# A change to a kernel

A Trainium2 kernel in raw Bass. Each change is traced through the code before it is run; then its result is given, and at the end why.

## The inputs

From the reference program:

~~~python
D_MODEL = 1024
BATCH = 1
SEQ = 512
DEPTH = 1
HEAD_DIM = 64
A_HEADS = 8
A_KV = 2
A_GROUP = A_HEADS // A_KV
A_WINDOW = 128
B_HEADS = 8
B_KV = 2
B_GROUP = B_HEADS // B_KV
CMP_LEN = 32
CMP_STRIDE = 16
CMP_HIDDEN = 256
SLC_LEN = 64
SLC_TOPK = 16
B_WINDOW = 512
Q_BLOCK = 128
REL_BUCKETS = 32
REL_MAX_EXACT = 16
REL_MAX_DIST = 128
PEER_HEADS = 8
PEER_KEYS = 128
PEER_EXPERTS = PEER_KEYS * PEER_KEYS
PEER_QDIM = 256
PEER_HALF = PEER_QDIM // 2
PEER_TOPK = 16
PEER_CHUNK = 128
PLE_DIM = 256
EPS = 1e-6
A_QW = A_HEADS * HEAD_DIM
A_KVW = A_KV * HEAD_DIM
B_QW = B_HEADS * HEAD_DIM
B_KVW = B_KV * HEAD_DIM
IN_SPLIT_SIZES = (A_QW, A_KVW, A_KVW, B_QW, B_KVW, B_KVW, B_KVW, B_KVW, B_KVW, B_KVW, 3 * B_HEADS, 2 * D_MODEL)
IN_COLS = sum(IN_SPLIT_SIZES)
kernel_name = "hybrid_swa_nsa_peer_block"
_drawn_inputs = setup_inputs
def setup_inputs(seed: int = 0) -> dict:
    key = jax.random.key(seed)
    ks = jax.random.split(key, 32)
    f32 = jnp.float32
    def nrm(k, shape, scale):
        return jax.random.normal(k, shape, f32) * scale
    L, D = DEPTH, D_MODEL
    return {
        'x': nrm(ks[0], (BATCH, SEQ, D), 1.0),
        'p': nrm(ks[1], (DEPTH, BATCH, SEQ, PLE_DIM), 1.0),
        'g_mix': 1.0 + nrm(ks[2], (L, D), 0.05),
        'w_in': nrm(ks[3], (L, D, IN_COLS), D ** -0.5),
        'a_sink': nrm(ks[4], (L, A_KV, A_GROUP), 0.5),
        'rel_bias': nrm(ks[5], (REL_BUCKETS, A_HEADS + B_HEADS), 0.5),
        'cmp_pos': nrm(ks[6], (L, CMP_LEN, HEAD_DIM), 0.1),
        'cmp_k_w1': nrm(ks[7], (L, CMP_LEN * HEAD_DIM, CMP_HIDDEN), (CMP_LEN * HEAD_DIM) ** -0.5),
        'cmp_k_w2': nrm(ks[8], (L, CMP_HIDDEN, HEAD_DIM), CMP_HIDDEN ** -0.5),
        'cmp_v_w1': nrm(ks[9], (L, CMP_LEN * HEAD_DIM, CMP_HIDDEN), (CMP_LEN * HEAD_DIM) ** -0.5),
        'cmp_v_w2': nrm(ks[10], (L, CMP_HIDDEN, HEAD_DIM), CMP_HIDDEN ** -0.5),
        'w_up_a': nrm(ks[11], (L, A_QW, D), A_QW ** -0.5),
        'w_up_b': nrm(ks[12], (L, B_QW, D), B_QW ** -0.5),
        'w_o': nrm(ks[13], (L, D, D), D ** -0.5),
        'g_ffn': 1.0 + nrm(ks[14], (L, D), 0.05),
        'peer_wq': nrm(ks[15], (L, D, PEER_HEADS * PEER_QDIM), D ** -0.5),
        'peer_k1': nrm(ks[16], (L, PEER_KEYS, PEER_HALF), PEER_HALF ** -0.5),
        'peer_k2': nrm(ks[17], (L, PEER_KEYS, PEER_HALF), PEER_HALF ** -0.5),
        'peer_u': nrm(ks[18], (L, PEER_EXPERTS, D), D ** -0.5),
        'peer_v': nrm(ks[19], (L, PEER_EXPERTS, D), 0.5),
        'g_ple': 1.0 + nrm(ks[20], (L, D), 0.05),
        'w_ple_gate': nrm(ks[21], (L, D, D), D ** -0.5),
        'w_ple': nrm(ks[22], (L, PLE_DIM, D), PLE_DIM ** -0.5),
        'g_final': 1.0 + nrm(ks[23], (D,), 0.05),
    }
def setup_inputs(seed=0):
    import zlib
    import numpy as np
    out = dict(_drawn_inputs(seed))
    spreads = {}
    factors = {'a_sink': 6.374, 'g_ple': 6.548}
    for name, (base, spread) in spreads.items():
        noise = np.random.default_rng([zlib.crc32(name.encode()), seed]).standard_normal(out[name].shape)
        drawn = base * np.exp(spread * noise) if base else spread * noise
        out[name] = __import__('jax').numpy.asarray(drawn.astype(out[name].dtype))
    for name, factor in factors.items():
        out[name] = (out[name] * factor).astype(out[name].dtype)
    return out
~~~

## The kernel

This version passes the check below. Parts that the changes do not touch are left out, as marked.

~~~python
import math
from contextlib import ExitStack
import numpy as np
import concourse.bass as bass
from concourse import mybir
D = 1024
S = 512
P = 128
TILES = S // P
KC = D // P
HALF = 512
DH = 64
# ... lines 13 to 16 left out
CMP_LEN, CMP_STRIDE, CMP_HID = 32, 16, 256
NCMP = S // CMP_STRIDE - CMP_LEN // CMP_STRIDE + 1
LPAIR = CMP_LEN // 2
PK = 128
PH = 8
TK = 16
COLS = PH * TK
PLE = 256
EPS = 1e-6
NEG = -1e30
# ... lines 27 to 53 left out
SLOTS = 8
NG = 2
DT = (TILES - NG) * P
CHUNKS = PK
SRING = 4
WGRP = 4
# ... lines 60 to 67 stand in the diff
DOT_OF_STEP = [-(-TOP_SPAN * s // TOP_UNITS) + 2 for s in range(TOP_UNITS)]
CHAINS = 6
LATE = 4
HT = 2 * P
# ... lines 72 to 85 left out
def build(nc, a, out):
    f32, i32, u32 = mybir.dt.float32, mybir.dt.int32, mybir.dt.uint32
    ALU, ACT, AX = mybir.AluOpType, mybir.ActivationFunctionType, mybir.AxisListType
    V, T, A, G = nc.vector, nc.tensor, nc.scalar, nc.gpsimd
    ctx = ExitStack()
    with ctx:
        def sb(name, shape, dt=f32):
            return ctx.enter_context(nc.sbuf_tensor(name, shape, dt))
        def sem(name):
            return ctx.enter_context(nc.semaphore(name))
        ident = sb("ident", [P, P])
        iota = sb("iota", [P, P])
        small = sb("small", [P, 8 + 8 + CMP_LEN + 8 + 256 + 256])
        gmix, gple = small[:, 0:8], small[:, 8:16]
        posT = small[:, 16:48]
        sink = small[:, 48:56]
        w2 = small[:, 56:312].rearrange("p (v h d) -> p v h d", v=2, h=2)
        pkeys = small[:, 312:568].rearrange("p (h n) -> p h n", h=2)
        eidx = sb("eidx", [P, NG * COLS], i32)
        gate = sb("gate", [P, NG * COLS])
        stat = sb("stat", [P, 64])
        dots = sb("dots", [P, NG, COLS])
        wts = sb("wts", [P, NG, COLS])
        relb = sb("relb", [BUCKETS + 1, 2 * HEADS])
        epsc = sb("epsc", [P, 1])
        candno = sb("candno", [P, NCAND])
        late_gelu = sb("late_gelu", [P, LATE, DT])
        ARENA = 50176
        ar = sb("arena", [P, ARENA])
        def place(start, shape, dt=None):
            n = int(np.prod(shape))
            assert start + n <= ARENA, (start, shape)
            v = ar[:, start:start + n]
            if dt is not None:
                v = v.bitcast(dt)
            if len(shape) == 2:
                v = v.rearrange("p (a b) -> p a b", a=shape[0])
            if len(shape) == 3:
                v = v.rearrange("p (a b c) -> p a b c", a=shape[0], b=shape[1])
            return v, start + n
# ... lines 126 to 131 left out
        stream, end = place(SRG, [SRING, D])
        assert end == ARENA
        early, _ = place(SL, [TILES, D])
        slots = [place(SL + i * D, [D])[0] for i in range(SLOTS - 2)] + [xs[:, t, :] for t in range(NG, TILES)]
# ... lines 136 to 143 stand in the diff
        at = 0
        hT, at = place(at, [KC, S])
# ... lines 146 to 167 left out
        mixed, _ = place(0, [CHUNKS, DT])
# ... lines 169 to 195 left out
        h2T1, h2e = place(H2, [KC, HT])
        assert h2e == SL
        tops, ra = place(120 * DT - 1808, [PH, TK])
        posu, ra = place(ra, [PH, TK], u32)
        posf, ra = place(ra, [PH, TK])
        esel, ra = place(ra, [PH, TK])
        gdif, ra = place(ra, [TILES, COLS])
        gsum, ra = place(ra, [PH])
        grec, ra = place(ra, [PH])
        first, ra = place(ra, [2, COLS])
# ... lines 206 to 211 stand in the diff
        assert ha == XS + NG * D
        wpg, ta = place(0, [KC, D])
        wple, ta = place(ta, [2, D])
        pT, ta = place(ta, [2, S])
        gfin, ta = place(ta, [D])
        tT, ta = place(ta, [2, KC, P])
        tsig, ta = place(ta, [2, D])
        tjunk, ta = place(ta, [D])
        assert ta <= 68 * DT
        hot, hot_end = place(cme, [S + P])
        assert hot_end <= SL
        hot = hot[0:BUCKETS + 1, :]
        psum = ctx.enter_context(nc.psum_tensor("psum", [P, 8, HALF], f32))
# ... lines 225 to 237 stand in the diff
        consts_loaded = sem("consts_loaded")
        rel_loaded = sem("rel_loaded")
# ... lines 240 to 288 left out
        matches_found = sem("matches_found")
        matches_numbered = sem("matches_numbered")
# ... lines 291 to 296 stand in the diff
        rows_back = sem("rows_back")
        stream_loaded = [sem(f"stream_loaded{i}") for i in range(SRING)]
        split_ready = sem("split_ready")
        dense_gates_ready = sem("dense_gates_ready")
        picks_turned = sem("picks_turned")
        picks_out = sem("picks_out")
        dense_scores = sem("dense_scores")
        dense_gelu = sem("dense_gelu")
        hot1_ready = sem("hot1_ready")
# ... lines 306 to 308 left out
        mix_applied = sem("mix_applied")
        mix_copied = sem("mix_copied")
# ... lines 311 to 330 left out
        SWA, SLC, WIN, CMP = range(4)
# ... lines 332 to 398 left out
        def _(sp):
# ... lines 400 to 404 left out
            for b in range(NBLK):
# ... lines 406 to 420 left out
                if b == B_WQ0 + RING:
                    sp.wait_ge(wo_added, 2 * NG)
                    for t in range(NG):
                        sp.dma_start(xdram[t, :, :], xs[:, t, :]).then_inc(rows_stashed, 16)
                if b == B_WQ1 + RING - 1:
                    sp.wait_ge(wo_added, 2 * TILES)
                    for t in range(NG, TILES):
                        sp.dma_start(xdram[t, :, :], xs[:, t, :]).then_inc(rows_stashed, 16)
            for i in range(2 * CHUNKS):
# ... lines 430 to 435 left out
                if i == CHUNKS + SRING - 1:
                    sp.wait_ge(mix_made, WG)
                    for t in range(NG):
                        sp.dma_start(xs[:, t, :], xdram[t, :, :]).then_inc(rows_back, 16)
                if i == CHUNKS + FIRST_TAIL:
                    sp.wait_ge(row_used, low_slots)
# ... lines 442 to 464 left out
        def _(pool):
            G.memset(epsc[:, :], EPS).then_inc(pool_consts_set, 1)
            G.iota(iota[:, :], pattern=[[1, P]], base=0, channel_multiplier=0,
                   allow_small_or_imprecise_dtypes=True).then_inc(pool_consts_set, 1)
            G.memset(ident[:, :], 0.0).then_inc(pool_consts_set, 1)
            G.memset(cmask, 0.0).then_inc(pool_consts_set, 1)
            pool.wait_ge(pool_consts_set, 4)
            G.affine_select(out=ident[:, :], in_=ident[:, :], compare_op=ALU.not_equal, fill=1.0, base=0,
                            pattern=[[-1, P]], channel_multiplier=1).then_inc(pool_consts_set, 1)
            G.affine_select(out=cmask, in_=cmask, compare_op=ALU.is_ge, fill=NEG, base=-(CMP_LEN - 1),
                            pattern=[[P, TILES], [-CMP_STRIDE, NCMP]], channel_multiplier=1).then_inc(pool_consts_set, 1)
            for i, (n, rh, br) in enumerate(BATCH):
                w = NCMP if br == CMP else P * len(key_tiles(n, br))
                pool.wait_ge(scale_ready, i + 1)
                for r in range(REP):
# ... lines 480 to 487 stand in the diff
                    pool.wait_ge(experts_known, 1)
                if n == 4 * 8:
                    pool.wait_ge(experts_known, 2)
                if n == COLS // 2:
                    pool.wait_ge(experts_known, 3)
                if n == COLS:
                    pool.wait_ge(experts_known, 4)
# ... lines 495 to 507 stand in the diff
                    pool.wait_ge(experts_known, 3)
                if t == 2:
# ... lines 510 to 513 left out
                G.tensor_copy(idxf, idxu[t % 2]).then_inc(numbers_step, 1)
                pool.wait_ge(numbers_step, steps + 1)
                i4 = idxf.rearrange("p (h s) k -> p h s k", s=2)
                G.tensor_scalar(i4[:, :, 0, :], i4[:, :, 0, :], float(PK), None, ALU.mult).then_inc(numbers_step, 1)
                pool.wait_ge(numbers_step, steps + 2)
                off = 0
                for a0, na, b0, b1 in LOW_RUNS + HIGH_RUNS:
                    nb = b1 - b0
                    d = cidx[:, :, off:off + na * nb].rearrange("p h (x y) -> p h x y", x=na)
                    last = G.tensor_tensor(d, i4[:, :, 0, a0:a0 + na].unsqueeze(3).broadcast_to([P, PH, na, nb]),
                                           i4[:, :, 1, b0:b1].unsqueeze(2).broadcast_to([P, PH, na, nb]), ALU.add)
                    off += na * nb
                last.then_inc(numbers_made, 1)
            def number_matches(t, c):
                h0, h1, k0, n = chain(c)
                eq = matches(t, c)
                pool.wait_ge(numbers_made, t)
                pool.wait_ge(matches_found, CHAINS * (t - 1) + c + 1)
# ... lines 532 to 545 stand in the diff
                        apply_late(FIRST_MIX + step - 1)
                        if step == WG:
                            for c in range(FIRST_MIX + WG, CHUNKS):
                                apply_late(c)
                for t in range(1, TILES):
                    step = FIRST_STEP[t]
                    after_low, after_high = [DOT_OF_STEP[step + x] + SLOTS for x in (2, 3)]
                    if n == (SLOTS - 1 if t == 1 else DOT_OF_STEP[step - 1] + SLOTS):
# ... lines 554 to 559 left out
        def _(act):
            nac = [0]
            def after(ins):
                nac[0] += 1
                ins.then_inc(act_step, 1)
                act.wait_ge(act_step, nac[0])
# ... lines 566 to 568 left out
            def first_root(t):
                A.activation(stat[:, 4 + t:5 + t], stat[:, t:t + 1], ACT.Sqrt, scale=1.0 / D,
                             bias=epsc[:, :]).then_inc(rms_ready, 1)
# ... lines 572 to 582 left out
            for k in range(KC):
                act.wait_ge(rows_turned, k + 1)
                A.activation(hT[:, k, :], ps[k][:, :], ACT.Copy, scale=gmix[:, k:k + 1]).then_inc(hT_ready, 1)
            for j in range(11):
                act.wait_ge(proj_ready, j + 1)
                q = j < 4 or 5 <= j < 9
                A.activation(qk[:, j, :], ps[j % 8], ACT.Copy, scale=SCALE if q else 1.0).then_inc(proj_out, 1)
            for t in range(TILES):
                act.wait_ge(proj_ready, ZT + t + 1)
                A.activation(vn[:, t, :], ps[(ZT + t) % 8][:, 0:NAT_COLS], ACT.Copy).then_inc(proj_out, 1)
# ... lines 593 to 601 left out
            def pt_evac(i):
                n, rh, br = BATCH[i]
                rowsn = NCMP if br == CMP else P
                for q in range(PAIRS[i], PAIRS[i + 1]):
                    if q % 2 == 0:
# ... lines 607 to 609 left out
                        A.activation(pts[0:rowsn, q % 4, :], ps[5 + q % 2][0:rowsn, :], ACT.Copy).then_inc(turned_out_act, 1)
            for i in range(len(BATCH) + 2):
                if i >= 2:
                    pt_evac(i - 2)
                if i < len(BATCH):
# ... lines 615 to 619 left out
                    for r in range(REP):
                        last = A.activation(sw[:, i % 3, r, 0:w], sw[:, i % 3, r, 0:w], ACT.Exp,
                                            bias=nm[:, i, r:r + 1], accum_out=den[:, i, r:r + 1])
# ... lines 623 to 632 left out
            def peer_norm(t0, t1):
                for t in range(t0, t1):
                    act.wait_ge(wo_added, 2 * t + 2)
                    norm_rows(t, 8, hn)
                    A.activation(stat[:, 12 + t:13 + t], stat[:, 8 + t:9 + t], ACT.Sqrt, scale=1.0 / D,
                                 bias=epsc[:, :]).then_inc(rms_ready, 1)
            def turned_evac(h2T, h):
                for b in range(4):
                    act.wait_ge(rows_turned, KC + 4 * h + b + 1)
                    A.activation(h2T[:, 2 * b:2 * b + 2, :], ps[4 * h + b].rearrange("p (a b) -> p a b", a=2),
                                 ACT.Copy).then_inc(hT_ready, 1)
            def query_evac(h, p):
                act.wait_ge(query_ready, PH * h + p + 1)
                A.activation(qT[:, 2 * p:2 * p + 2, :], ps[4 + p % 2].rearrange("p (a b) -> p a b", a=2),
                             ACT.Copy).then_inc(query_out, 1)
            def score_evac(h, p):
                act.wait_ge(keyscores_ready, PH * h + p + 1)
                for t in range(2):
                    A.activation(s12[2 * h + t][:, 2 * p:2 * p + 2, :],
                                 ps[6 + p % 2][:, t * 2 * PK:(t + 1) * 2 * PK].rearrange("p (a b) -> p a b", a=2),
                                 ACT.Copy).then_inc(keyscores_out, 1)
# ... lines 654 to 659 left out
            def gate_exp(t):
                act.wait_ge(gate_args_ready, t + 1)
                A.activation(gdif[:, t, :], gdif[:, t, :], ACT.Exp).then_inc(gate_exps_ready, 1)
            def tail_norm(o):
                t = ORDER[o]
                act.wait_ge(sum_out, o + 1)
                A.activation(tjunk, xs[:, t, :], ACT.Square, accum_out=stat[:, 16 + t:17 + t]).then_inc(tail_rms, 1)
                act.wait_ge(tail_rms, 2 * o + 1)
                A.activation(stat[:, 32 + t:33 + t], stat[:, 16 + t:17 + t], ACT.Sqrt, scale=1.0 / D, bias=epsc[:, :]).then_inc(tail_rms, 1)
            def tail_gate(o):
                t = ORDER[o]
                act.wait_ge(tail_rrms, o + 1)
                for c in range(2):
                    act.wait_ge(tail_gate_made, 2 * o + c + 1)
                    A.activation(tsig[:, o % 2, c * HALF:(c + 1) * HALF], ps[TURN_BANK[o] + c], ACT.Sigmoid,
                                 scale=stat[:, 36 + t:37 + t]).then_inc(tail_gate_ready, 1)
            def tail_last_norm(o):
                t = ORDER[o]
                act.wait_ge(tail_added, o + 1)
                A.activation(tjunk, xs[:, t, :], ACT.Square, accum_out=stat[:, 20 + t:21 + t]).then_inc(final_rms, 1)
                act.wait_ge(final_rms, 2 * o + 1)
                A.activation(stat[:, 40 + t:41 + t], stat[:, 20 + t:21 + t], ACT.Sqrt, scale=1.0 / D, bias=epsc[:, :]).then_inc(final_rms, 1)
            def tail_last_in_halves():
# ... lines 683 to 685 left out
                for c in range(2):
                    half = slice(c * HALF, (c + 1) * HALF)
                    act.wait_ge(tail_gate_made, 2 * o + c + 1)
                    A.activation(tsig[:, o % 2, half], ps[TURN_BANK[o] + c], ACT.Sigmoid,
                                 scale=stat[:, 36 + t:37 + t]).then_inc(tail_gate_ready, 1)
# ... lines 691 to 693 left out
                    A.activation(tjunk[:, half], xs[:, t, half], ACT.Square,
                                 accum_out=stat[:, 48 + c:49 + c]).then_inc(final_rms, 1)
                    act.wait_ge(final_rms, 2 * o + 2 * c + 1)
                    if c == 0:
                        A.activation(stat[:, 50:51], stat[:, 48:49], ACT.Identity, scale=1.0 / D,
                                     bias=epsc[:, :]).then_inc(final_rms, 1)
                    else:
                        A.activation(stat[:, 40 + t:41 + t], stat[:, 49:50], ACT.Sqrt, scale=1.0 / D,
                                     bias=stat[:, 50:51]).then_inc(final_rms, 1)
# ... lines 703 to 706 left out
            for t in range(NG):
                act.wait_ge(rows_normed, TILES + NG)
                A.activation(dot_rows[t], hn[t], ACT.Copy).then_inc(dot_rows_ready, 1)
            turned_evac(h2T1, 1)
            heads_evac(1)
# ... lines 712 to 729 stand in the diff
                act.wait_ge(mix_made, g + 1)
                A.activation(mixed[:, c0:CHUNKS, WGRP * g:WGRP * (g + 1)],
                             mix_bank(g).rearrange("p (j c) -> p c j", j=WGRP)[:, c0:CHUNKS, :],
                             ACT.Copy).then_inc(mix_copied, 1)
            def part_hots(g):
                if g >= 2:
                    act.wait_ge(mix_made, g - 1)
                for j in range(WGRP):
                    tok = WGRP * g + j
                    last = A.activation(hot2[:, g % 2, j, :], iota[:, :], ACT.Abs, scale=-1.0,
                                        bias=pickT[:, 1, tok:tok + 1])
                last.then_inc(hot2_apart, 1)
            def gate_hots(g):
# ... lines 743 to 756 stand in the diff
                    act.wait_ge(picks_out, 3)
                g = c - FIRST_MIX
                if 1 <= g <= WG:
                    copy_mix(g - 1)
                if 0 <= g + 1 < WG:
                    if g == -1:
# ... lines 763 to 770 stand in the diff
                    gate_exp(3)
                if c == FIRST_MIX + 8:
# ... lines 773 to 787 left out
        def _(dve):
            ndv = [0]
            def after(ins):
                ndv[0] += 1
                ins.then_inc(dve_step, 1)
                dve.wait_ge(dve_step, ndv[0])
            V.memset(relb[BUCKETS:BUCKETS + 1, :], NEG).then_inc(mask_row_set, 1)
            def first_square(t):
                dve.wait_ge(x_loaded[t], 16)
                V.tensor_tensor_reduce(out=early[:, t, :], in0=xs[:, t, :], in1=xs[:, t, :], scale=1.0, scalar=0.0,
                                       op0=ALU.mult, op1=ALU.add, accum_out=stat[:, t:t + 1]).then_inc(squares_ready, 1)
            def first_norm(t):
                dve.wait_ge(rms_ready, t + 1)
                after(V.reciprocal(stat[:, 24 + t:25 + t], stat[:, 4 + t:5 + t]))
                V.tensor_scalar(early[:, t, :], xs[:, t, :], stat[:, 24 + t:25 + t], None, ALU.mult).then_inc(rows_normed, 1)
# ... lines 803 to 819 left out
            for kv in range(2):
                j = 11 + kv
                dve.wait_ge(proj_ready, j + 1)
                for g in range(GROUPS):
                    src = ps[j % 8][g * DH:(g + 1) * DH, :]
                    for par in range(2):
# ... lines 826 to 828 left out
                        V.tensor_tensor(cm[par * DH:(par + 1) * DH, kv, :, g * NCMP:(g + 1) * NCMP], v, pos,
                                        ALU.add).then_inc(windows_ready, 1)
# ... lines 831 to 840 left out
            def scores(i):
# ... lines 842 to 855 left out
                for j in range(4):
# ... lines 857 to 859 left out
                    bias = (biasA if br == SWA else biasB)[:, h, w - 1::-1]
                    dve.wait_ge(scores_ready, 4 * i + j + 1)
                    V.tensor_tensor_reduce(out=sw[:, i % 3, u, 0:w], in0=ps[j][:, 0:w], in1=bias,
                                           scale=1.0, scalar=sink[:, h:h + 1] if br == SWA else NEG,
# ... lines 864 to 866 left out
                if br == SWA:
                    after(ins)
                    ins = V.tensor_tensor(by_group(esk[:, i, :]), heads_of(sink, rh), by_group(nm[:, i, :]), ALU.add)
# ... lines 870 to 999 left out
            def number_experts(t, h0, h1, k0, n):
                nh = h1 - h0
                eq = scratch(t)[:, 0:nh * 8 * n].rearrange("p (h k c) -> p h k c", h=nh, k=8)
                shape = [P, nh, 8, n]
# ... lines 1004 to 1007 left out
            def find_matches(t, c):
                h0, h1, k0, n = chain(c)
                shape = [P, h1 - h0, 8, n]
# ... lines 1011 to 1047 left out
            def tail_turned(o):
                for c in range(2):
                    dve.wait_ge(tail_turned_pe, 2 * o + c + 1)
                    V.tensor_tensor(tT[:, o % 2, 4 * c:4 * c + 4, :], ps[TURN_BANK[o] + c].rearrange("p (a b) -> p a b", a=4),
                                    gple[:, 4 * c:4 * c + 4].unsqueeze(2).broadcast_to([P, 4, P]), ALU.mult).then_inc(tail_lhs_ready, 1)
            def tail_add(o):
# ... lines 1054 to 1060 left out
                V.tensor_tensor(xs[:, t, :], xs[:, t, :], tsig[:, o % 2, :], ALU.add).then_inc(tail_added, 1)
            def tail_out(o):
# ... lines 1063 to 1065 left out
                V.scalar_tensor_tensor(xs[:, t, :], xs[:, t, :], stat[:, 44 + t:45 + t], gfin,
                                       ALU.mult, ALU.mult).then_inc(tile_done, 1)
            def add_in_halves():
# ... lines 1069 to 1071 left out
                for c in range(2):
# ... lines 1073 to 1075 left out
                    V.tensor_tensor(xs[:, t, half], xs[:, t, half], tsig[:, o % 2, half], ALU.add).then_inc(tail_added, 1)
            def out_in_halves():
# ... lines 1078 to 1081 left out
                for c in range(2):
                    half = slice(c * HALF, (c + 1) * HALF)
                    V.scalar_tensor_tensor(xs[:, t, half], xs[:, t, half], stat[:, 44 + t:45 + t], gfin[:, half],
                                           ALU.mult, ALU.mult).then_inc(tile_done, 1)
            def add_dense(t):
# ... lines 1087 to 1089 left out
                else:
                    dve.wait_ge(values_made, CHUNKS)
# ... lines 1092 to 1111 left out
            add_mixer(3)
            peer_norm(2, 4)
# ... lines 1114 to 1120 stand in the diff
                                       scale=1.0, scalar=0.0, op0=ALU.mult, op1=ALU.add,
                                       accum_out=dots[:, t, col:col + 1]).then_inc(row_used, 1)
            def weigh(t):
                dve.wait_ge(gelu_ready, t + 1)
                V.tensor_tensor(wts[:, t, :], dots[:, t, :], gate[:, t * COLS:(t + 1) * COLS],
                                ALU.mult).then_inc(weights_ready, 1)
# ... lines 1127 to 1133 stand in the diff
                if k == 0:
                    V.tensor_scalar(early_sum, row_slot(n), w, None, ALU.mult).then_inc(row_used, 1)
# ... lines 1136 to 1142 stand in the diff
                dve.wait_ge(row_gathered[n % SLOTS], 16 * (n // SLOTS + 1))
                if k == k0 + 1:
                    V.tensor_scalar(odd, row, w, None, ALU.mult).then_inc(row_used, 1)
                    return
                to = odd if (k - k0) % 2 else xs[:, t, :] if t else early_sum
# ... lines 1148 to 1154 stand in the diff
                V.tensor_tensor(xs[:, t, :], xs[:, t, :], odd, ALU.add).then_inc(sum_out, 1)
            def apply_mix(g):
                c0 = first_copied(g)
                dve.wait_ge(mix_copied, g + 1)
                dve.wait_ge(dense_gelu, c0)
                at = mixed[:, 0:c0, WGRP * g:WGRP * (g + 1)]
                V.tensor_tensor(at, at, mix_bank(g).rearrange("p (j c) -> p c j", j=WGRP)[:, 0:c0, :],
                                ALU.mult).then_inc(mix_applied, 1)
            def later_top(t, step):
# ... lines 1164 to 1174 left out
                if step == 4:
                    for c in range(3, CHAINS):
                        sum_matches(t, c)
                    if t < NG:
                        publish(t, 0, PH, 0, TK)
                    else:
                        split(t)
# ... lines 1182 to 1187 stand in the diff
            dve.wait_ge(dot_rows_ready, NG)
            dve.wait_ge(rows_turned, KC + 8)
            for k in range(EARLY_DOTS):
                dot(*divmod(k, COLS))
                step, off = divmod((k - 2) * TOP_UNITS, TOP_SPAN)
# ... lines 1193 to 1203 left out
                    gates(0)
                    gates(1)
# ... lines 1206 to 1227 stand in the diff
                taken += more
            for k in range(early_sums, COLS):
                accumulate(0, k)
            close(0)
            weigh(1)
            dve.wait_ge(sum_out, 1)
            for k in range(COLS):
# ... lines 1235 to 1238 left out
                    tail_turned(0)
                if k == 84:
# ... lines 1241 to 1255 stand in the diff
                if k == 122:
                    tail_out(1)
# ... lines 1258 to 1265 left out
        def _(pe):
# ... lines 1267 to 1530 left out
            def turn_picks():
                pe.wait_ge(split_ready, 2)
                pe.wait_ge(dense_gates_ready, 2)
                for t in range(2):
                    T.transpose(ps[4][:, t * P:(t + 1) * P], first[:, t, :], ident[:, :])
                for t in range(2):
                    last = T.transpose(ps[4][:, DT + t * P:DT + (t + 1) * P], second[:, t, :], ident[:, :])
                last.then_inc(picks_turned, 1)
# ... lines 1539 to 1551 stand in the diff
                last.then_inc(mix_made, 1)
            for c in range(CHUNKS):
                if c == TURN_AT:
                    turn_picks()
                u = next_block(c)
                if c < 2:
                    pe.wait_ge(keyscores_out, 4 * PH - 2 + 2 * c)
# ... lines 1559 to 1572 stand in the diff
                    last = T.matmul(ps[VALUE_BANK[t] + h], mixed[:, c, t * P:(t + 1) * P],
                                    stream[:, c % SRING, h * HALF:(h + 1) * HALF],
                                    start=(c == 0), stop=(c == CHUNKS - 1))
                return last
            for c in range(CHUNKS - SRING):
# ... lines 1578 to 1584 left out
                values(c, 1).then_inc(values_made, 1)
# ... lines 1586 to 1589 left out
            for c in range(CHUNKS - SRING, CHUNKS):
                values(c, 1).then_inc(values_made, 1)
# ... lines 1592 to 1601 left out
def lay_out(i):
# ... lines 1603 to 1631 left out
    small = np.concatenate([
# ... lines 1633 to 1664 left out
    got = run_bass_kernel_spmd(nc, [arrays], core_ids=[0])
    return got.results[0]["out"].reshape(OUT_SHAPE)
~~~

## The check

Each version is built for the chip and then run in the instruction-level simulator with its race detector on. The run must end, and the outputs must be finite and agree with the reference within bounds. A version can fail by a data race, a semaphore race, a deadlock, NaN or inf, wrong values, a read of memory that it has not written, or a refusal by the build. The simulator fills memory that was never written with NaN and refuses most reads of bytes that still belong to an earlier tile.

## Change 1, to the kernel above

~~~diff
--- before.py
+++ after.py
@@ -60,8 +60,15 @@
 WG = DT // WGRP
 FIRST_MIX = 62
 TURN_AT = 60
-EARLY_DOTS = 134
-STEP_ROWS = (2, 2, 3)
+EARLY_DOTS = 136
+STEP_ROWS = (2, 2, 2, 2, 3)
+MID = 16
+MID_PARTS = P // MID
+MID_AT = 176
+MID_GELU = FIRST_MIX + 30
+MID_BACK = FIRST_MIX + 36
+DN = DT - MID
+MID_FIRST = DN // WGRP
 TOP_UNITS = 23
 TOP_SPAN = 119
 FIRST_STEP = {1: 0, 2: 13, 3: 18}
@@ -136,8 +143,11 @@
         assert SL + (SLOTS - 2) * D <= XS
         def rows_taken(step):
             return EARLY_DOTS + sum(STEP_ROWS[s % len(STEP_ROWS)] for s in range(step))
-        early_sums = rows_taken(WG + 1) - NG * COLS
-        low_slots = NG * COLS + -(-early_sums // SLOTS) * SLOTS
+        u_rows = NG * COLS + MID
+        early_sums = rows_taken(WG + 1) - u_rows
+        low_slots = u_rows + -(-early_sums // SLOTS) * SLOTS
+        def u_row(i):
+            return i if i < MID_AT else i + MID
         vslots = slots[:SLOTS - 2] + [place(H2 + i * D, [D])[0] for i in range(2)]
         def row_slot(n):
             return (slots if n < low_slots else vslots)[n % SLOTS]
@@ -206,6 +216,15 @@
         second, ra = place(ra, [2, COLS])
         gateD, ra = place(ra, [2, COLS])
         assert ra == 120 * DT
+        mid_h, rm = place(120 * DT - 1808, [D])
+        mid_pick, rm = place(rm, [2, P])
+        mid_sel, rm = place(rm, [2, MID])
+        mid_idx, rm = place(rm, [MID], i32)
+        mid_dots, rm = place(rm, [MID])
+        mid_same_part, rm = place(rm, [MID_PARTS])
+        mid_same_token, rm = place(rm, [MID])
+        mid_wide, rm = place(rm, [P])
+        assert rm <= 120 * DT
         pickT, _ = place(ODD, [4, DT])
         hot1, ha = place(XS, [2, WGRP, P])
         hot2, ha = place(ha, [2, WGRP, P])
@@ -225,13 +244,15 @@
         ps = [psum[:, i, :] for i in range(8)]
         dot_rows = [psum[:, 2 * t:2 * t + 2, :].rearrange("p a b -> p (a b)") for t in range(NG)]
         def chunk_scores(c):
-            return ps[6 + c % 2][:, 0:DT]
+            return ps[6 + c % 2][:, 0:DN]
         def mix_bank(g):
             return ps[4 + g % 2]
         def groups_before(c):
             return min(max(c - FIRST_MIX, 0), WG)
         def first_copied(g):
-            return FIRST_MIX + g + 1
+            return FIRST_MIX + g + 1 if g < MID_FIRST else 0
+        def late_groups(c):
+            return min(groups_before(c), MID_FIRST)
         rdram = nc.dram_tensor("bias_rows", (2 * HEADS, S + P), f32, kind="Internal").ap()
         xdram = nc.dram_tensor("late_rows", (TILES, P, D), f32, kind="Internal").ap()
         x_loaded = [sem(f"x_loaded{t}") for t in range(TILES)]
@@ -291,6 +312,13 @@
         gate_args_ready = sem("gate_args_ready")
         gate_exps_ready = sem("gate_exps_ready")
         experts_known = sem("experts_known")
+        mid_spread = sem("mid_spread")
+        mid_known = sem("mid_known")
+        mid_rows_made = sem("mid_rows_made")
+        mid_rows_out = sem("mid_rows_out")
+        mid_gelu = sem("mid_gelu")
+        mid_weighed = sem("mid_weighed")
+        mid_weights_out = sem("mid_weights_out")
         row_gathered = [sem(f"row_gathered{b}") for b in range(SLOTS)]
         row_used = sem("row_used")
         rows_stashed = sem("rows_stashed")
@@ -480,8 +508,22 @@
                     last = G.tensor_scalar(sw[:, i % 3, r, 0:w], sw[:, i % 3, r, 0:w],
                                            scl[:, i, r:r + 1], None, ALU.mult)
                 last.then_inc(probs_ready, 1)
+            def fetch(n, table, picks):
+                if n >= SLOTS:
+                    pool.wait_ge(row_used, n - SLOTS + 1)
+                if low_slots <= n < low_slots + SLOTS and n % SLOTS >= SLOTS - 2:
+                    pool.wait_ge(dense_scores, CHUNKS)
+                G.indirect_dma_start(out=row_slot(n), out_offset=None, in_=table,
+                                     in_offset=bass.IndirectOffsetOnAxis(ap=picks, axis=0)
+                                     ).then_inc(row_gathered[n % SLOTS], 16)
             def gather(n):
-                values, k = divmod(n, NG * COLS)
+                if MID_AT <= n < MID_AT + MID:
+                    c = n - MID_AT
+                    if c == 0:
+                        pool.wait_ge(mid_known, 1)
+                    fetch(n, a["u"], mid_idx[:, c:c + 1])
+                    return
+                values, k = divmod(n - MID if n >= MID_AT else n, NG * COLS)
                 col = k // COLS * COLS + PICK_ORDER[k % COLS]
                 if n == 0:
                     pool.wait_ge(merged, 2 * KC)
@@ -495,13 +537,7 @@
                 if n == SLOTS - 2:
                     pool.wait_ge(rows_stashed, 16 * TILES)
                     pool.wait_ge(rows_normed, 2 * TILES)
-                if n >= SLOTS:
-                    pool.wait_ge(row_used, n - SLOTS + 1)
-                if low_slots <= n < low_slots + SLOTS and n % SLOTS >= SLOTS - 2:
-                    pool.wait_ge(dense_scores, CHUNKS)
-                G.indirect_dma_start(out=row_slot(n), out_offset=None, in_=a["v"] if values else a["u"],
-                                     in_offset=bass.IndirectOffsetOnAxis(ap=eidx[:, col:col + 1], axis=0)
-                                     ).then_inc(row_gathered[n % SLOTS], 16)
+                fetch(n, a["v"] if values else a["u"], eidx[:, col:col + 1])
             def number_pairs(t):
                 steps = 2 * (t - 1)
                 if t == 1:
@@ -532,14 +568,14 @@
                 G.tensor_tensor(eq, eq, cidx[:, h0:h1, 0:n].unsqueeze(2).broadcast_to([P, h1 - h0, 8, n]),
                                 ALU.mult).then_inc(matches_numbered, 1)
             def apply_late(c):
-                late = WGRP * groups_before(c)
+                late = WGRP * late_groups(c)
                 if late == 0:
                     return
                 pool.wait_ge(dense_gelu, c + 1)
-                pool.wait_ge(mix_copied, groups_before(c))
+                pool.wait_ge(mix_copied, late_groups(c))
                 G.tensor_tensor(mixed[:, c, 0:late], mixed[:, c, 0:late], late_gelu[:, c % LATE, 0:late],
                                 ALU.mult).then_inc(late_applied, 1)
-            for n in range(2 * NG * COLS):
+            for n in range(2 * NG * COLS + MID):
                 gather(n)
                 for step in range(1, WG + 1):
                     if n == rows_taken(step) + SLOTS - 1:
@@ -712,18 +748,18 @@
             gate_exp(0)
             gate_exp(1)
             def gelu_dots(t):
-                act.wait_ge(row_used, COLS * (t + 1))
+                act.wait_ge(row_used, u_row(COLS * (t + 1) - 1) + 1)
                 A.activation(dots[:, t, :], dots[:, t, :], ACT.Gelu_apprx_tanh).then_inc(gelu_ready, 1)
             def dense_activate(c):
-                late = WGRP * groups_before(c)
+                late = WGRP * late_groups(c)
                 sc = chunk_scores(c)
                 act.wait_ge(dense_scores, c + 1)
                 if late:
                     if c - LATE > FIRST_MIX:
                         act.wait_ge(late_applied, c - LATE - FIRST_MIX)
                     last = A.activation(late_gelu[:, c % LATE, 0:late], sc[:, 0:late], ACT.Gelu_apprx_tanh)
-                if late < DT:
-                    last = A.activation(mixed[:, c, late:DT], sc[:, late:DT], ACT.Gelu_apprx_tanh)
+                if late < DN:
+                    last = A.activation(mixed[:, c, late:DN], sc[:, late:DN], ACT.Gelu_apprx_tanh)
                 last.then_inc(dense_gelu, 1)
             def copy_mix(g):
                 c0 = first_copied(g)
@@ -743,14 +779,17 @@
                 act.wait_ge(hot2_apart, g + 1)
                 for j in range(WGRP):
                     tok = WGRP * g + j
-                    last = A.activation(hot2[:, g % 2, j, :], hot2[:, g % 2, j, :], ACT.Relu,
-                                        scale=pickT[:, 3, tok:tok + 1], bias=pickT[:, 2, tok:tok + 1])
+                    if g < MID_FIRST:
+                        last = A.activation(hot2[:, g % 2, j, :], hot2[:, g % 2, j, :], ACT.Relu,
+                                            scale=pickT[:, 3, tok:tok + 1], bias=pickT[:, 2, tok:tok + 1])
+                    else:
+                        last = A.activation(hot2[:, g % 2, j, :], hot2[:, g % 2, j, :], ACT.Relu, scale=-1.0, bias=1.0)
                 last.then_inc(hot2_gated, 1)
             for c in range(CHUNKS):
                 if c == 8:
                     act.wait_ge(experts_known, 3)
                 if c == TURN_AT:
-                    act.wait_ge(picks_turned, 2)
+                    act.wait_ge(picks_turned, 3)
                     A.activation(pickT[:, 0:2, :], ps[4].rearrange("p (a b) -> p a b", a=2), ACT.Copy).then_inc(picks_out, 1)
                     A.activation(pickT[:, 2, :], ps[5][:, 0:DT], ACT.Copy).then_inc(picks_out, 1)
                     A.activation(pickT[:, 3, :], ps[5][:, 0:DT], ACT.Copy, scale=-1.0).then_inc(picks_out, 1)
@@ -763,8 +802,17 @@
                         act.wait_ge(rows_stashed, 16 * TILES)
                     part_hots(g + 1)
                 dense_activate(c)
+                if c == TURN_AT + 1:
+                    act.wait_ge(mid_rows_made, 1)
+                    for b in range(2):
+                        A.activation(mid_h[:, b * HALF:(b + 1) * HALF], ps[4 + b], ACT.Copy).then_inc(mid_rows_out, 1)
+                if c == MID_BACK:
+                    A.activation(pickT[:, 2, DN:DT], ps[6 + c % 2][:, DT:DT + MID], ACT.Copy).then_inc(mid_weights_out, 1)
                 if 0 <= g + 1 < WG:
                     gate_hots(g + 1)
+                if c == MID_GELU:
+                    act.wait_ge(row_used, MID_AT + MID)
+                    A.activation(mid_dots, mid_dots, ACT.Gelu_apprx_tanh).then_inc(mid_gelu, 1)
                 if c == 40:
                     gate_exp(2)
                 if c == 54:
@@ -1114,7 +1162,7 @@
             number_high(0, 3)
             publish(0, 0, 8, 8, 16)
             def dot(t, k):
-                n = t * COLS + k
+                n = u_row(t * COLS + k)
                 col = PICK_ORDER[k]
                 dve.wait_ge(row_gathered[n % SLOTS], 16 * (n // SLOTS + 1))
                 V.tensor_tensor_reduce(out=row_slot(n), in0=dot_rows[t], in1=row_slot(n),
@@ -1127,7 +1175,7 @@
                 dve.wait_ge(weights_ready, t + 1)
             early_sum = psum[:, 0:2, :].rearrange("p a b -> p (a b)")
             def sum_early(k):
-                n = NG * COLS + k
+                n = u_rows + k
                 w = wts[:, 0, PICK_ORDER[k]:PICK_ORDER[k] + 1]
                 dve.wait_ge(row_gathered[n % SLOTS], 16 * (n // SLOTS + 1))
                 dve.wait_ge(row_used, n)
@@ -1136,7 +1184,7 @@
                     return
                 V.scalar_tensor_tensor(early_sum, row_slot(n), w, early_sum, ALU.mult, ALU.add).then_inc(row_used, 1)
             def accumulate(t, k):
-                n = (NG + t) * COLS + k
+                n = u_rows + t * COLS + k
                 w = wts[:, t, PICK_ORDER[k]:PICK_ORDER[k] + 1]
                 k0 = 0 if t else early_sums
                 row = row_slot(n)
@@ -1148,7 +1196,7 @@
                 dve.wait_ge(row_used, n if k == k0 else n - 1)
                 V.scalar_tensor_tensor(to, row, w, to, ALU.mult, ALU.add).then_inc(row_used, 1)
             def close(t):
-                dve.wait_ge(row_used, (NG + t + 1) * COLS)
+                dve.wait_ge(row_used, u_rows + (t + 1) * COLS)
                 if t == 0:
                     dve.wait_ge(rows_back, 16 * NG)
                     after(V.tensor_tensor(xs[:, t, :], xs[:, t, :], early_sum, ALU.add))
@@ -1182,6 +1230,14 @@
             def make_hots(g):
                 if g >= 2:
                     dve.wait_ge(mix_made, g - 1)
+                if g >= MID_FIRST:
+                    dve.wait_ge(mid_weights_out, 1)
+                    for j in range(WGRP):
+                        tok = WGRP * g + j
+                        last = V.tensor_scalar(hot1[:, g % 2, j, :], iota[:, :], pickT[:, 0, tok:tok + 1],
+                                               pickT[:, 2, tok:tok + 1], ALU.is_equal, ALU.mult)
+                    last.then_inc(hot1_ready, 1)
+                    return
                 V.tensor_tensor(hot1[:, g % 2, :, :], iota[:, :].unsqueeze(1).broadcast_to([P, WGRP, P]),
                                 pickT[:, 0, WGRP * g:WGRP * (g + 1)].unsqueeze(2).broadcast_to([P, WGRP, P]),
                                 ALU.is_equal).then_inc(hot1_ready, 1)
@@ -1206,22 +1262,51 @@
                 if k == EARLY_DOTS - 13:
                     gates(2)
                     gates(3)
+            def spread_picks():
+                apart = [P, 2, MID_PARTS, MID]
+                V.tensor_reduce(mid_same_part, ident[:, :].rearrange("p (q c) -> p q c", c=MID), AX.X, ALU.add)
+                after(V.tensor_reduce(mid_same_token, ident[:, :].rearrange("p (q c) -> p c q", c=MID), AX.X, ALU.add))
+                V.tensor_tensor(mid_pick.rearrange("p a (q c) -> p a q c", c=MID),
+                                ps[5][:, DT:2 * DT].rearrange("p (a q c) -> p a q c", a=2, c=MID),
+                                mid_same_part.unsqueeze(1).unsqueeze(3).broadcast_to(apart), ALU.mult).then_inc(mid_spread, 1)
+                dve.wait_ge(mid_spread, 1)
+                after(V.tensor_reduce(mid_sel, mid_pick.rearrange("p a (q c) -> p a c q", c=MID), AX.X, ALU.add))
+                V.tensor_copy(mid_idx, mid_sel[:, 0, :]).then_inc(mid_known, 1)
+            def mid_dot(c):
+                n = MID_AT + c
+                if c == 0:
+                    dve.wait_ge(mid_rows_out, 2)
+                dve.wait_ge(row_gathered[n % SLOTS], 16 * (n // SLOTS + 1))
+                V.tensor_tensor_reduce(out=row_slot(n), in0=mid_h, in1=row_slot(n), scale=1.0, scalar=0.0,
+                                       op0=ALU.mult, op1=ALU.add, accum_out=mid_dots[:, c:c + 1]).then_inc(row_used, 1)
+            def weigh_mid():
+                dve.wait_ge(mid_gelu, 1)
+                after(V.tensor_tensor(mid_dots, mid_dots, mid_sel[:, 1, :], ALU.mult))
+                shape = [P, MID_PARTS, MID]
+                V.tensor_tensor(mid_wide.rearrange("p (q c) -> p q c", c=MID), mid_dots.unsqueeze(1).broadcast_to(shape),
+                                mid_same_part.unsqueeze(2).broadcast_to(shape), ALU.mult).then_inc(mid_weighed, 1)
             def take_row(n):
-                if n < NG * COLS:
-                    dot(*divmod(n, COLS))
+                if MID_AT <= n < MID_AT + MID:
+                    mid_dot(n - MID_AT)
                     return
-                if n == NG * COLS:
+                if n < u_rows:
+                    dot(*divmod(n - MID if n >= MID_AT else n, COLS))
+                    return
+                if n == u_rows:
                     weigh(0)
-                sum_early(n - NG * COLS)
+                sum_early(n - u_rows)
             dve.wait_ge(picks_out, 3)
             dve.wait_ge(rows_stashed, 16 * TILES)
             make_hots(0)
+            spread_picks()
             taken = EARLY_DOTS
             for s in range(WG + 1):
                 if s + 1 < WG:
                     make_hots(s + 1)
-                if s >= 1:
+                if 1 <= s <= MID_FIRST:
                     apply_mix(s - 1)
+                if s == MID_GELU - FIRST_MIX + 3:
+                    weigh_mid()
                 more = STEP_ROWS[s % len(STEP_ROWS)]
                 for n in range(taken, taken + more):
                     take_row(n)
@@ -1241,15 +1326,15 @@
                     tail_add(0)
                 if k == 90:
                     tail_out(0)
-                if k == 102:
+                if k == 92:
                     add_dense(2)
-                if k == 103:
+                if k == 93:
                     add_dense(3)
                     tail_scale(1)
-                if k == 105:
+                if k == 95:
                     tail_turned(1)
                     tail_scale(2)
-                if k == 106:
+                if k == 96:
                     tail_turned(2)
                 if k == 119:
                     tail_add(1)
@@ -1539,13 +1624,27 @@
                 for t in range(2):
                     last = T.transpose(ps[5][:, t * P:(t + 1) * P], gateD[:, t, :], ident[:, :])
                 last.then_inc(picks_turned, 1)
+                last_tokens = ident[:, P - MID:P].unsqueeze(1).broadcast_to([P, MID_PARTS, MID])
+                T.matmul(ps[5][:, DT:DT + P], last_tokens, esel.rearrange("p h k -> p (h k)"), start=True, stop=True)
+                T.matmul(ps[5][:, DT + P:DT + 2 * P], last_tokens, gateD[:, 1, :], start=True,
+                         stop=True).then_inc(picks_turned, 1)
+            def mid_rows():
+                pe.wait_ge(picks_out, 3)
+                pe.wait_ge(mid_spread, 1)
+                for k in range(KC):
+                    last = T.matmul(ps[4 + k // 4][:, (k % 4) * P:(k % 4 + 1) * P],
+                                    h2T1[:, k, DN:DT].unsqueeze(1).broadcast_to([P, MID_PARTS, MID]), ident[:, :],
+                                    start=True, stop=True)
+                last.then_inc(mid_rows_made, 1)
             def mix(g):
                 pe.wait_ge(hot1_ready, g + 1)
                 pe.wait_ge(hot2_gated, g + 1)
                 if g < 2:
-                    pe.wait_ge(picks_out, 3)
+                    pe.wait_ge(mid_rows_out, 2)
+                elif g - 2 < MID_FIRST:
+                    pe.wait_ge(mix_applied, g - 1)
                 else:
-                    pe.wait_ge(mix_applied, g - 1)
+                    pe.wait_ge(mix_copied, g - 1)
                 for j in range(WGRP):
                     last = T.matmul(mix_bank(g)[:, j * P:(j + 1) * P], hot1[:, g % 2, j, :], hot2[:, g % 2, j, :],
                                     start=True, stop=True)
@@ -1559,14 +1658,20 @@
                 else:
                     pe.wait_ge(dense_gelu, c - 1)
                 for k in range(KC):
-                    last = T.matmul(chunk_scores(c), u[:, k * P:(k + 1) * P], h2T1[:, k, :], start=(k == 0), stop=(k == KC - 1))
+                    last = T.matmul(chunk_scores(c), u[:, k * P:(k + 1) * P], h2T1[:, k, 0:DN], start=(k == 0), stop=(k == KC - 1))
+                if c == MID_BACK:
+                    pe.wait_ge(mid_weighed, 1)
+                    last = T.matmul(ps[6 + c % 2][:, DT:DT + MID], mid_wide, mid_same_token, start=True, stop=True)
                 last.then_inc(dense_scores, 1)
+                if c == TURN_AT + 1:
+                    mid_rows()
                 if c == 0:
                     scores(1, PH - 1)
                 if 0 <= c - FIRST_MIX < WG:
                     mix(c - FIRST_MIX)
             pe.wait_ge(dense_gelu, CHUNKS)
-            pe.wait_ge(mix_applied, WG)
+            pe.wait_ge(mix_applied, MID_FIRST)
+            pe.wait_ge(mix_copied, WG)
             pe.wait_ge(late_applied, CHUNKS - 1 - FIRST_MIX)
             def values(c, t):
                 for h in range(2):
~~~

### Trace

1. Hunks in order.
 - Constants: EARLY_DOTS 134→136, STEP_ROWS of five entries, MID=16, MID_AT=176, MID_GELU=92, MID_BACK=98, DN=240, MID_FIRST=60.
 - Row numbering: `u_rows`=272, `u_row`.
 - Arena: eight `mid_*` views from `120 * DT - 1808`.
 - PSUM: `chunk_scores` is 240 wide; `first_copied` returns 0 for g≥60; `late_groups` capped at 60.
 - Seven semaphores.
 - Pool: `fetch`, MID rows from `mid_idx`, `late_groups`.
 - ACT: picks_turned 3, copies into `mid_h` at c=61, `pickT[:, 2, 240:256]` at c=98, gelu on `mid_dots` at c=92, Relu for g≥60.
 - DVE: renumbered rows, `make_hots` for g≥60, `spread_picks`, `mid_dot`, `weigh_mid`, moved tail steps.
 - PE: two matmuls in `turn_picks` into bank 5, `mid_rows` into banks 4 and 5, `mix` waits, a matmul at c=98.

2. Arena addresses. DT=256, so the base is 30720−1808=28912.
 - The old views are tops, posu, posf and esel at 128 each, gdif 512, gsum and grec 16, first, second and gateD 256 each: 1808, which matches the assert.
 - The new ones: mid_h 28912–29935, mid_pick 29936–30191, mid_sel 30192–30223, mid_idx 30224–30239, mid_dots 30240–30255, mid_same_part 30256–30263, mid_same_token 30264–30279, mid_wide 30280–30407.
 - The end is below 30720, so the new assert holds and the build has space.

3. Are old contents overwritten while still needed? esel (offsets 384–511) and gateD are operands of the new bank 5 matmuls. The last of these raises picks_turned to 3 (one in the first group, one in the second, one here), ACT waits for 3 before picks_out, and DVE waits `picks_out, 3` before `spread_picks`. ACT's write of mid_h follows mid_rows_made. Those old tenants are out in time.

4. Do banks 4 and 5 conflict at c=61? PE `mid_rows` waits picks_out 3 (ACT's reads of both banks) and `mid_spread, 1` (the DVE read of bank 5's upper half). `mix(0)` and `mix(1)` wait `mid_rows_out, 2`. The banks are handed over properly. The two start=True matmuls in bank 5 write disjoint columns and nothing accumulates after them; the Trainium skill says clearing the bits leaves data alone.

5. Who else owns 28912–30407? `mixed, _ = place(0, [CHUNKS, DT])` covers 0–32767. Chunk 113 starts at 28928, chunk 117 at 29952, chunk 118 at 30208. So the mid views are bytes of mixed chunks 112 to 118. Does anything write those chunks early? `dense_activate(c)` reaches chunk 113 only at c=113. `copy_mix(g)`, however, writes `mixed[:, c0:CHUNKS, WGRP * g:WGRP * (g + 1)]` with c0 = 63+g: every later chunk through 127.
 - g=0, run at c=63: columns 0–3 of chunks 63..127. That includes 28928–28931 in mid_h, 29952–29955 in mid_pick, and 30208–30211, which is mid_sel[:,1,0:4].
 - g=4..7, at c=67..70: columns 16–31 of chunk 118 are 30224–30239, exactly mid_idx.
 - g=8..11: mid_dots. g=12,13: mid_same_part. g=14..17: mid_same_token. g=18..49: mid_wide.
 In the passing version the area was dead after the transposes at c=60; now it is live until c=98.

6. Is copy_mix(0) ordered after the DVE's use? ACT waits `mix_made, 1`. PE `mix(0)` waits hot1_ready 1, hot2_gated 1 and mid_rows_out 2. hot1_ready 1 comes from `make_hots(0)`, before `spread_picks`. mid_rows_out leads back through mid_rows_made to `mid_spread, 1`, raised by the tensor_tensor that writes mid_pick. After that increment DVE still runs `V.tensor_reduce(mid_sel, mid_pick...)` and `V.tensor_copy(mid_idx, mid_sel...)`. No printed wait on the path to copy_mix(0) covers the reduce: mid_known is waited on by Pool only. ACT's write to 29952–29955 and DVE's read of mid_pick are therefore unordered, and so are both engines' writes to 30208–30211.

7. Could timing conceal this? The reduce may well finish first, but nothing makes it do so. A second pair is independent: `mid_dot(0)` is row 176. Rows taken are 136+11 per five steps: 169 after 15 steps, 171, 173, 175 after 18, so row 176 falls in s=18. By then DVE has waited mix_copied 18 through `apply_mix(17)`, so columns 0–71 of each affected chunk in mid_h are already gate data. copy_mix(18) needs from DVE hot1_ready 19 and, through `mix(18)`, mix_applied 17, both raised before these dots, so its writes into mid_h (29000–29003, chunk 113) are unordered with the DVE reads.

8. The values are lost in any order that lets these copies land. Row 176 is gathered after `row_used, 169`, about the end of s=14. `apply_mix(13)` has then waited mix_copied 14, so copies 4..7 are complete and mid_idx holds float gate bits: zero becomes index 0, a nonzero gate is a huge integer beyond the 16384 rows. An out-of-bounds gather would follow at that later point. In turn `weigh_mid` writes mid_wide over gates in chunk 118.

9. Remaining waits, for deadlock. ACT at c=92 needs row_used 192; 191 rows are taken after 25 steps, and s=25 takes 191 and 192. That step needs mix_copied 25, from copy_mix(24) at ACT c=87. `weigh_mid` at s=33 needs copy_mix(32) at c=95, before PE blocks at c=98. Pool's late step 26 comes at n=193+7=200 and needs row_used 193, given by s=25. No cycle appears in the printed lines.

10. New operands. mid_weights' matmul sits in columns 256–271 of a score bank beside finished scores, and dense_scores follows it, so ACT reads complete data. Repeating free-axis patterns on SBUF matmul operands keep partition dim 0 intact. No refusal is established.

11. Ranking: the unordered copy_mix(0) against the mid_sel reduce is met first, around chunk 63. The overwritten mid_idx with its out-of-range gather comes several steps later, and wrong dots later still. With the race detector on, the forecast is a data race between ACT and DVE on the arena bytes shared by `mixed` and the `mid_*` views.

Verdict before the run: it fails with a data race (chance of passing: 3 in 100).

### Result

The version was refused by the build.

~~~text
AssertionError: matmul: the stationary operand (lhsT) lowers to [[128, 128], [0, 8], [1, 16]], which must be a [K, M] pattern with exactly one free dimension (got 3 dims including the partition dim); slice or rearrange lhsT so its free dims merge (the compiler back end: "RHS AP can only have one free dimension")
  line 1769, in kernel: build(nc, aps, out)
  line 1350, in build: @block.tensor
  line 1654, in _: turn_picks()
  line 1628, in turn_picks: T.matmul(ps[5][:, DT:DT + P], last_tokens, esel.rearrange("p h k -> p (h k)"), start=True, stop=True)
~~~

## Trying a fix

The build refuses the stationary operand [[128, 128], [0, 8], [1, 16]]: the partition dimension, then `last_tokens` repeating 16 identity columns 8 times. A zero step cannot merge with the run, so two free dimensions remain where one is allowed. The added `turn_picks` matmuls bring this about, and the same slip stands in `mid_rows` with `h2T1[:, k, DN:DT]`. Repair must supply 128 real columns. `wts` is idle until `weigh(0)` and `late_gelu` until chunk 63, so both can hold such copies without new space. Steps 5 to 8 also found the `mid_*` views under `copy_mix`. Columns 240 to 255 of `mixed` stay unused until group 60, so long-lived values fit there, with `mid_pick` and `mid_wide` in `wts`.

~~~diff
--- before.py
+++ after.py
@@ -217,13 +217,15 @@
         gateD, ra = place(ra, [2, COLS])
         assert ra == 120 * DT
-        mid_h, rm = place(120 * DT - 1808, [D])
-        mid_pick, rm = place(rm, [2, P])
-        mid_sel, rm = place(rm, [2, MID])
-        mid_idx, rm = place(rm, [MID], i32)
-        mid_dots, rm = place(rm, [MID])
-        mid_same_part, rm = place(rm, [MID_PARTS])
-        mid_same_token, rm = place(rm, [MID])
-        mid_wide, rm = place(rm, [P])
-        assert rm <= 120 * DT
+        mid_h = mixed[:, 0:D // MID, DN:DT]
+        mid_pick = wts[:, :, :]
+        mid_sel = mixed[:, 113:115, DN:DT]
+        mid_idx, _ = place(115 * DT + DN, [MID], i32)
+        mid_dots = mixed[:, 116, DN:DT]
+        mid_same_part = mixed[:, 117, DN:DN + MID_PARTS]
+        mid_same_token = mixed[:, 118, DN:DT]
+        mid_wide = wts[:, 0, :]
+        last_tokens = wts[:, 1, :]
+        assert LATE * DT == KC * P
+        token_cols = late_gelu[:, :, :].rearrange("p a b -> p (a b)").rearrange("p (k m) -> p k m", k=KC)
         pickT, _ = place(ODD, [4, DT])
         hot1, ha = place(XS, [2, WGRP, P])
@@ -806,5 +808,6 @@
                     act.wait_ge(mid_rows_made, 1)
                     for b in range(2):
-                        A.activation(mid_h[:, b * HALF:(b + 1) * HALF], ps[4 + b], ACT.Copy).then_inc(mid_rows_out, 1)
+                        A.activation(mid_h[:, b * HALF // MID:(b + 1) * HALF // MID, :],
+                                     ps[4 + b].rearrange("p (a b) -> p a b", b=MID), ACT.Copy).then_inc(mid_rows_out, 1)
                 if c == MID_BACK:
                     A.activation(pickT[:, 2, DN:DT], ps[6 + c % 2][:, DT:DT + MID], ACT.Copy).then_inc(mid_weights_out, 1)
@@ -1261,8 +1264,12 @@
                     gates(1)
                 if k == EARLY_DOTS - 13:
+                    after(V.tensor_copy(last_tokens.rearrange("p (q c) -> p q c", c=MID),
+                                        ident[:, P - MID:P].unsqueeze(1).broadcast_to([P, MID_PARTS, MID])))
                     gates(2)
                     gates(3)
             def spread_picks():
                 apart = [P, 2, MID_PARTS, MID]
+                after(V.tensor_copy(token_cols.rearrange("p k (q c) -> p k q c", c=MID),
+                                    h2T1[:, :, DN:DT].unsqueeze(2).broadcast_to([P, KC, MID_PARTS, MID])))
                 V.tensor_reduce(mid_same_part, ident[:, :].rearrange("p (q c) -> p q c", c=MID), AX.X, ALU.add)
                 after(V.tensor_reduce(mid_same_token, ident[:, :].rearrange("p (q c) -> p c q", c=MID), AX.X, ALU.add))
@@ -1278,6 +1285,7 @@
                     dve.wait_ge(mid_rows_out, 2)
                 dve.wait_ge(row_gathered[n % SLOTS], 16 * (n // SLOTS + 1))
-                V.tensor_tensor_reduce(out=row_slot(n), in0=mid_h, in1=row_slot(n), scale=1.0, scalar=0.0,
-                                       op0=ALU.mult, op1=ALU.add, accum_out=mid_dots[:, c:c + 1]).then_inc(row_used, 1)
+                row = row_slot(n).rearrange("p (a b) -> p a b", b=MID)
+                after(V.tensor_tensor(row, row, mid_h, ALU.mult))
+                V.tensor_reduce(mid_dots[:, c:c + 1], row_slot(n), AX.X, ALU.add).then_inc(row_used, 1)
             def weigh_mid():
                 dve.wait_ge(mid_gelu, 1)
@@ -1625,5 +1633,4 @@
                     last = T.transpose(ps[5][:, t * P:(t + 1) * P], gateD[:, t, :], ident[:, :])
                 last.then_inc(picks_turned, 1)
-                last_tokens = ident[:, P - MID:P].unsqueeze(1).broadcast_to([P, MID_PARTS, MID])
                 T.matmul(ps[5][:, DT:DT + P], last_tokens, esel.rearrange("p h k -> p (h k)"), start=True, stop=True)
                 T.matmul(ps[5][:, DT + P:DT + 2 * P], last_tokens, gateD[:, 1, :], start=True,
@@ -1634,5 +1641,5 @@
                 for k in range(KC):
                     last = T.matmul(ps[4 + k // 4][:, (k % 4) * P:(k % 4 + 1) * P],
-                                    h2T1[:, k, DN:DT].unsqueeze(1).broadcast_to([P, MID_PARTS, MID]), ident[:, :],
+                                    token_cols[:, k, :], ident[:, :],
                                     start=True, stop=True)
                 last.then_inc(mid_rows_made, 1)
~~~

Every new stationary operand becomes 128 contiguous columns. `gates(3)` likely signals after the identity copy, and `mid_spread` follows the token copy. The strips survive all copies before group 60, and ACT at chunk 61 has passed the PE's last read of `late_gelu`. No arena space is added. Risks are an unprinted tenant of chunks 62 and 63, a left-out wait on old row counts, and a refusal of some new view. Those unseen lines weigh most. Chance of passing: 62 in 100.

The patched version failed with a data race.

~~~text
RaceCondition: Single-core race (core 0)
WRITE(arena) without proper synchronization with prior op READ(arena) which is Activation instruction #1057, but this WRITE is only synchronized with Activation instructions through #1051.
Prior Instruction I-5059 : ACT Activation wait:S[mix_made]>=62 out=[dt.float32@arena_set+42496:[[50176, 128], [1, 128]]] in=[dt.float32@iota_set:[[128, 128], [1, 128]], dt.float32@arena_set+45564:[[50176, 128], [1, 1]], -1, 0] func=ActivationFunctionType.Abs 
[cut]
~~~

### A second try, on top of the first

The stationary refusal is gone, the build passed, and a fault it hid now shows. The prior READ is ACT's Abs in `part_hots(63)`: it waits mix_made 62, writes hot2 and reads `pickT[:, 1, 252]` at 45564, so `ODD` is 45056. The message is cut before it names the WRITE. It is likely DVE's first write of `odd`, in `accumulate(0, 8)`, over those bytes. The kernel ordered it through `apply_mix(63)`, which waits mix_copied 64. The change's line `if 1 <= s <= MID_FIRST:` ends DVE's last such wait at 60, hence the coverage only through #1051. The repair must restore a wait for ACT's last picks read. `copy_mix(63)` follows `part_hots(63)` in ACT order, so mix_copied `WG` covers every group, and one wait before the accumulate loop precedes all writes of `odd`.

~~~diff
--- before.py
+++ after.py
@@ -1320,4 +1320,5 @@
                     take_row(n)
                 taken += more
+            dve.wait_ge(mix_copied, WG)
             for k in range(early_sums, COLS):
                 accumulate(0, k)
~~~

DVE reaches the wait after all 64 groups of hots and rows below 279. ACT's `copy_mix(63)` at chunk 126 needs nothing later from DVE, and Pool still feeds those rows before its last late step, so no deadlock is expected. The wait orders every reader of `pickT` before `odd`. What remains is a further race or wrong tail values behind left-out lines, chiefly around the moved tail steps and row counts. Chance of passing: 72 in 100.

The patched version passed the check.

The run confirms that both repairs together pass the check; the patched version was not run on a chip. The last patch cures the race: ACT's picks read is now ordered before `odd`. That DVE's `odd` is the WRITE, and where it lies, was inferred, because the message is cut and the line that places `odd` is left out. The second try was wrong to derive the coverage through #1051 from the wait for 60. Counted back from #1057, the first Abs of `part_hots(63)`, #1051 is the activation of `dense_activate(123)`. The printed order that reaches it is Pool's `apply_late(123)`, which runs before Pool gathers row 280, the row that `accumulate(0, 8)` waits for. The wait for 60 covers less than that, and neither covers the Abs. `accumulate(0, 7)`, which does not touch `odd`, also waits, as the first `accumulate` did before the change. A wait on `hot2_apart` would be narrower. `mid_dot` loses its fused reduce.

## Why change 1 failed

The deciding rule comes from the message: lhsT must be `[K, M]` with exactly one free dimension. The other stationary operands printed, apart from the one in `mid_rows`, such as `u[:, k * P:(k + 1) * P]` and `hot1[:, g % 2, j, :]`, are already single-run slices.

The run of the first try showed a second fault. A buffer that another engine reads may be written again only where the write is ordered after the last of those reads, by a wait or a chain of waits. `apply_mix` carried that order for DVE while it ran for all 64 groups.

On a chip. The build refuses this version, so no program exists and nothing reaches a chip.

The trace in hindsight. Step 10 went wrong: "Repeating free-axis patterns on SBUF matmul operands keep partition dim 0 intact. No refusal is established." It tested only the partition dimension and did not count the free dimensions of the stationary operand.

Step 11 therefore ranked a race first, though a refusal by the build precedes any schedule.

The overlap arithmetic of steps 5 to 8 recounts correctly, and the printed waits leave that race open, but it was not run: the first try moved the `mid_*` views as it cured the refusal.

The race that did show is a different one. Step 9 looked through the waits for deadlock only. It did not ask what else the wait inside `apply_mix` had ordered before the change capped it at `MID_FIRST`.

To carry over. When a change gives a matmul a new stationary operand, write out its step and count pairs and check that the free dimensions merge into one. A `broadcast_to` that repeats a run of several columns does not merge; one way out is to copy it first to a contiguous run. When a change ends a loop of waits early, list every later access that relied on the waits it drops.
